# A change to a kernel

A Trainium2 kernel in raw Bass. Each change is traced through the code before it is run; then its result is given, and at the end why.

## The inputs

From the reference program:

~~~python
D_MODEL = 1024
BATCH = 1
SEQ = 512
DEPTH = 2
CTX_LEN = 256
GRID_W = 64
HEAD_DIM = 64
N_GROUPS = 4
GROUP_HEADS = D_MODEL // (N_GROUPS * HEAD_DIM)
GW = GROUP_HEADS * HEAD_DIM
D_MIX = N_GROUPS * GW
DIFF_HALF = HEAD_DIM // 2
Q_BLOCK = 128
ROPE_BASE = 10000.0
DECAY_LORA = 64
ICLR_LORA = 64
GATE_LORA = 128
RWKV_GN_EPS = 64e-5
RWKV_COLS = 3 * GW + 2 * DECAY_LORA + 2 * ICLR_LORA + GATE_LORA
GDN_CONV = 3
GDN_CHUNK = 64
GDN_COLS = 4 * GW + 4 * GROUP_HEADS
WIN_H = 8
WIN_W = 16
ATTN_COLS = 3 * GW
IN_COLS = ATTN_COLS + RWKV_COLS + GDN_COLS + ATTN_COLS
PEER_HEADS = 8
PEER_KEYS = 128
PEER_EXPERTS = PEER_KEYS * PEER_KEYS
PEER_QDIM = 256
PEER_HALF = PEER_QDIM // 2
PEER_TOPK = 16
PEER_BLOCK = 128
DN_ALPHA = (2 * DEPTH) ** 0.25
DN_BETA = (8 * DEPTH) ** -0.25
LN_EPS = 1e-5
kernel_name = 'hybrid_diffusion_parallel_groups_peer'
F32 = jnp.float32
~~~

The reference program's inputs, by name, type and shape:

~~~text
x: float32 [1, 512, 1024]
c: float32 [1, 1024]
ctx: float32 [1, 256, 1024]
c_ctx: float32 [1024]
w_ada: float32 [2, 1024, 6144]
b_ada: float32 [2, 6144]
w_in: float32 [2, 1024, 3728]
w_out: float32 [2, 1024, 1024]
ln_mix_g: float32 [2, 1024]
ln_mix_b: float32 [2, 1024]
ln_ffn_g: float32 [2, 1024]
ln_ffn_b: float32 [2, 1024]
diff_lam: float32 [2, 4, 32]
diff_norm_g: float32 [2, 64]
rwkv_mu: float32 [2, 2, 1152]
rwkv_w0: float32 [2, 2, 256]
rwkv_w2: float32 [2, 2, 64, 256]
rwkv_a0: float32 [2, 2, 256]
rwkv_a2: float32 [2, 2, 64, 256]
rwkv_g2: float32 [2, 128, 256]
rwkv_kk: float32 [2, 256]
rwkv_ka: float32 [2, 256]
rwkv_rk: float32 [2, 4, 64]
rwkv_ln_g: float32 [2, 256]
rwkv_ln_b: float32 [2, 256]
gdn_conv: float32 [2, 3, 768]
gdn_a_log: float32 [2, 2, 4]
gdn_dt_bias: float32 [2, 2, 4]
gdn_norm_g: float32 [2, 64]
nat_rpb: float32 [2, 4, 15, 31]
peer_wq: float32 [2, 1024, 2048]
peer_keys: float32 [2, 8, 2, 128, 128]
peer_u: float32 [2, 16384, 1024]
peer_v: float32 [2, 16384, 1024]
~~~

## The kernel

This version passes the check below. Parts that the changes do not touch are left out, as marked.

~~~python
from contextlib import ExitStack, contextmanager
import numpy as np
import concourse.bass as bass
import concourse.mybir as mybir
F32 = mybir.dt.float32
U32 = mybir.dt.uint32
ALU = mybir.AluOpType
ACT = mybir.ActivationFunctionType
X = mybir.AxisListType.X
P = 128
D = 1024
SEQ = 512
CTX = 256
TOK = CTX + SEQ
TILES = TOK // P
# ... lines 16 to 18 left out
HD = 64
HEADS = 4
GW = HEADS * HD
# ... lines 22 to 36 left out
C = 64
# ... lines 38 to 40 left out
PH, PK, TOPK = 8, 128, 16
EXPERTS = PK * PK
SLOTS = PH * TOPK
# ... lines 44 to 49 left out
def constants():
# ... lines 51 to 65 left out
    rope = np.zeros((2, TOK, HD), np.float32)
# ... lines 67 to 74 left out
    c["k_rope"] = np.ascontiguousarray(rope.reshape(2, TILES, P, HD).transpose(1, 2, 0, 3))
# ... lines 76 to 92 left out
def stage(nc, *names, pool_dmas=False):
    with ExitStack() as es:
        sems = [es.enter_context(nc.semaphore(n)) for n in names]
# ... lines 96 to 144 left out
def ada_stage(nc, t, s, consts):
    rounds = 2
    with ExitStack() as es:
# ... lines 148 to 152 left out
        ps = es.enter_context(psum(nc, 0, "ada_ps", [P, rounds, 512]))
        with stage(nc, "cond_in", "zeroed", "bias_in", "silu_done", "round_done", "row_done", "rows_out", "w0_in", "w1_in") as \
# ... lines 155 to 177 left out
            def _(act):
                act.wait_ge(zeroed, 1)
                act.wait_ge(cond_in, 16)
                act.activation(cond[:, :, 0:2], cc[:], ACT.Silu).then_inc(silu_done, 1)
# ... lines 182 to 197 left out
def attention_stages(nc, l, t, s, consts):
    with ExitStack() as es:
        sb = lambda n, sh: es.enter_context(sbuf(nc, l, n, sh))
        b = {"qA": sb("at_qA", [P, 2, TOK]), "kA": sb("at_kA", [P, 2, TOK]), "qD": sb("at_qD", [P, 2, TOK]),
             "kD": sb("at_kD", [P, 2, TOK]), "vA": sb("at_vA", [P, TILES, GW]), "vD": sb("at_vD", [P, TILES, GW]),
             "lam": sb("at_lam", [P, 8]), "g": sb("at_g", [P, HD])}
        qk_stage(nc, l, t, s, b, consts)
        attend_stage(nc, l, t, s, b, consts)
def qk_stage(nc, l, t, s, b, consts):
    with ExitStack() as es:
        sb = lambda n, sh: es.enter_context(sbuf(nc, l, "qk_" + n, sh))
        a, d, tab, rot, t2 = [[sb(f"{n}{u}", sh) for u in range(2)]
                              for n, sh in (("a", [P, 512]), ("d", [P, 512]), ("tab", [P, 2, HD]), ("rot", [P, 512]), ("t2", [P, 512]))]
        lv, pr, lam = sb("lv", [P, 4, 32]), sb("lv_prod", [P, 2, 32]), b["lam"]
        ps = es.enter_context(psum(nc, l, "qk_ps", [P, 2, 2, 4, P]))
# ... lines 213 to 215 left out
        with stage(nc, "in0", "in1", "v_in", "lv_in", "rot_ready", "tr_done", "copied", "dots_ready", "exps_ready", "dve_step") as \
# ... lines 217 to 219 left out
            def _(sp):
                for i in range(TILES):
# ... lines 222 to 230 left out
                for v, col in (("vA", COL_A), ("vD", COL_D)):
                    for first, last in ((0, CTX_TILES), (CTX_TILES, TILES)):
# ... lines 233 to 236 left out
            def _(v):
                link = chained(v, dve_step)
                for i in range(TILES):
# ... lines 240 to 257 left out
            def _(pe):
                for i in range(TILES):
# ... lines 260 to 271 left out
            def _(act):
                for i in range(TILES):
                    cols = slice(i * P, (i + 1) * P)
                    for n, (bank, q, k) in enumerate(((1, "qD", "kD"), (0, "qA", "kA"))):
                        act.wait_ge(tr_done, 2 * i + n + 1)
                        act.activation(b[q][:, :, cols], ps[:, i % 2, bank, 0:2], ACT.Copy, scale=HD ** -0.5 if q == "qD" else 1.0).then_inc(copied, 1)
                        act.activation(b[k][:, :, cols], ps[:, i % 2, bank, 2:4], ACT.Copy).then_inc(copied, 1)
                act.wait_ge(dots_ready, 1)
                act.activation(lam[:, 4:6], lam[:, 2:4], ACT.Exp).then_inc(exps_ready, 1)
def attend_stage(nc, l, t, s, b, consts):
    tiles = list(range(CTX_TILES, TILES)) + (list(range(CTX_TILES)) if l + 1 < DEPTH else [])
# ... lines 283 to 290 left out
    with ExitStack() as es:
        sb = lambda n, sh: es.enter_context(sbuf(nc, l, "at_" + n, sh))
        eA, eD = [[sb(f"{n}{u}", sh) for u in range(2)] for n, sh in (("eA", [P, 2, TOK]), ("eD", [P, TOK]))]
        pA, pD = [[sb(f"{n}{u}", [P, TOK]) for u in range(2)] for n in ("pA", "pD")]
        ptA, ptD = [[sb(f"{n}{u}", [P, TILES, P]) for u in range(2)] for n in ("ptA", "ptD")]
        sA, sD = [[sb(f"{n}{u}", [P, 4, 2]) for u in range(2)] for n in ("sA", "sD")]
        bias = [sb(f"bias{u}", [P, HEADS, SEQ]) for u in range(2)]
        o, sq, r = sb("o", [P, TILES, 2, GW]), sb("sq", [P, TILES, GW]), sb("r", [P, 3, TILES * HEADS])
# ... lines 299 to 301 left out
        ps = es.enter_context(psum(nc, l, "at_ps", [P, 8, 512]))
# ... lines 303 to 305 left out
        TURN, OUT = 6, 7
        with stage(nc, "scoreA_done", "scoreD_done", "expA_done", "expD_done", "maxA_ready", "maxD_ready", "probsA_ready", "probsD_ready", "bias0_in", "bias1_in",
# ... lines 308 to 369 left out
            def _(pe):
                def score_A(x):
# ... lines 372 to 374 left out
                    for c0 in range(0, keys_of(x), 512):
                        c1 = min(keys_of(x), c0 + 512)
                        for u in range(2):
                            at = 64 * (h % 2) + 32 * u
                            mm = pe.matmul(slotsA[:, u, c0:c1], b["qA"][at:at + 32, h // 2, i * P:(i + 1) * P], b["kA"][at:at + 32, h // 2, c0:c1], start=True, stop=True)
                            if c1 == keys_of(x):
                                mm.then_inc(scoreA_done, 1)
                def score_D(x):
                    i, h = pairs[x]
                    at = 64 * (h % 2)
                    if x:
                        pe.wait_ge(expD_done, x)
                    for c0 in range(0, keys_of(x), 512):
                        c1 = min(keys_of(x), c0 + 512)
                        mm = pe.matmul(slotD[:, c0:c1], b["qD"][at:at + 64, h // 2, i * P:(i + 1) * P], b["kD"][at:at + 64, h // 2, c0:c1], start=True, stop=True)
                    mm.then_inc(scoreD_done, 1)
                def turn(x, g, k):
# ... lines 392 to 396 left out
                    for kt in range(first, end):
                        tr = pe.transpose(ps[:, TURN, (kt - first) * P:(kt - first + 1) * P], (pA, pD)[g][x % 2][:, kt * P:(kt + 1) * P], consts["ident"][:])
                    tr.then_inc(turned, 1)
                def weigh(x, g):
# ... lines 401 to 406 left out
                    for kt in range(nk):
                        mm = pe.matmul(ps[:, OUT, g * GW + h * HD:g * GW + (h + 1) * HD], pt[:, kt, :], v[:, kt, h * HD:(h + 1) * HD], start=(kt == 0), stop=(kt == nk - 1))
# ... lines 409 to 445 left out
            def _(act):
# ... lines 447 to 459 left out
                def keep_turned(x, g):
                    if x >= 2:
                        act.wait_ge(av_done, 2 * (x - 2) + g + 1)
                    for k, (first, end) in enumerate(groups_of(x)):
                        act.wait_ge(turned, turn_at[(x, g, k)] + 1)
                        act.activation((ptA, ptD)[g][x % 2][:, first:end].rearrange("p k n -> p (k n)"), ps[:, TURN, 0:(end - first) * P], ACT.Copy).then_inc(pt_ready, 1)
# ... lines 466 to 481 left out
            def _(v):
# ... lines 483 to 524 left out
                def squares(m):
# ... lines 526 to 529 left out
                    link(v.tensor_reduce(r[:, 2, cols], sq[:, first:end].rearrange("p n (h e) -> p (n h) e", e=HD), X, ALU.add))
                    v.tensor_scalar(r[:, 0, cols], r[:, 2, cols], 1.0 / HD, NORM_EPS, ALU.mult, ALU.add).then_inc(sq_ready, 1)
                def normed(m):
                    first, end = BATCHES[m]
                    cols = slice(first * HEADS, end * HEADS)
                    heads = lambda x: x.rearrange("p n (h e) -> p n h e", e=HD)
                    v.wait_ge(root_done, m + 1)
                    link(v.reciprocal(r[:, 2, cols], r[:, 1, cols]))
                    link(v.tensor_tensor(heads(sq[:, first:end]), heads(o[:, first:end, 0]),
                                         r[:, 2, cols].rearrange("p (n h) -> p n h", h=HEADS).unsqueeze(3).to_broadcast([P, end - first, HEADS, HD]), ALU.mult))
                    v.tensor_tensor(o[:, first:end, 0].rearrange("p n (h e) -> p n h e", e=HD), heads(sq[:, first:end]),
                                    b["g"][:].unsqueeze(1).unsqueeze(1).to_broadcast([P, end - first, HEADS, HD]), ALU.mult).then_inc(o_ready, 1)
                for x in range(NX + 2):
                    if x >= 2 and x % HEADS == 1:
                        keep_out((x - 2) // HEADS)
                        if x == HEADS * BATCHES[0][1] + 1:
                            squares(0)
                    if x < NX:
                        max_A(x)
                    if 1 <= x <= NX:
                        probs_D(x - 1)
                    if x < NX:
                        max_D(x)
                        probs_A(x)
                    if x == 0 and later:
                        v.wait_ge(ab_in, 16 * (1 + 4 * DEPTH))
                        for m, (ll, a) in enumerate(later):
                            if a in (1, 4):
                                link(v.tensor_scalar(arow[:, m], arow[:, m], 1.0, None, ALU.add))
                    if x == HEADS * BATCHES[0][1] + 2:
                        normed(0)
                squares(1)
                normed(1)
def head_bc(x):
    return x.unsqueeze(2).to_broadcast(list(x.shape) + [HD])
def by_head(x):
    return x.rearrange("p (h e) -> p h e", e=HD)
def heads_of(x):
# ... lines 568 to 574 stand in the diff
    if l + 1 == DEPTH and i < CTX_TILES:
        for a, b in UNREAD:
            if a <= first < b:
                first = min(b, end)
            if a < end <= b:
                end = max(a, first)
    return first - col, end - col
def projection_order():
    jobs = [("norm", i, h) for i in range(2) for h in range(2)]
    load = 0
    for tiles in ((0, 1), (2, 3), (4, 5)):
        for n in range(len(SCAN_CHUNKS)):
            jobs += [("scan", i, n, load) for i in tiles]
            if tiles == (0, 1) and n < 4:
                jobs += [("norm", 2 + n, h) for h in range(2)]
            load += 1
    for n in range(len(ATTN_CHUNKS)):
        jobs += [("attn", i, n, load) for i in range(TILES)]
        load += 1
    return jobs, load
def inflow_stage(nc, l, t, s, consts):
    W, V = RWKV_COLS, GDN_QKV
    ND = 2 * HEADS
    NO = 3
    jobs, n_loads = projection_order()
    chunk_of = lambda job: (SCAN_CHUNKS if job[0] == "scan" else ATTN_CHUNKS)[job[2]]
    products = [r for r, job in enumerate(jobs) if job[0] != "norm"]
    order_of = {r: n for n, r in enumerate(products)}
    last_of = {jobs[r][3]: r for r in products}
    load_chunk = {jobs[r][3]: chunk_of(jobs[r]) for r in products}
    norm_job = {job[1:]: r for r, job in enumerate(jobs) if job[0] == "norm"}
    def needed(i):
        last = 1 if i < CTX_TILES else min(i + 1, TILES - 1)
        return max(order_of[r] for r in products if jobs[r][0] == "scan" and jobs[r][1] <= last)
    with ExitStack() as es:
        sb = lambda n, sh: es.enter_context(sbuf(nc, l, "pp_" + n, sh))
        uT, w = sb("uT", [P, KT, TOK]), [sb(f"win{u}", [P, KT, WCHUNK]) for u in range(2)]
        o = [sb(f"pout{u}", [P, WCHUNK]) for u in range(NO)]
        h, mod = [sb(f"h{u}", [P, D]) for u in range(2)], sb("mod", [P, 2, D])
        stats, mv = [sb(f"stats{u}", [P, 2, 6]) for u in range(2)], [sb(f"mv{u}", [P, 8]) for u in range(2)]
        mu, w2, a2, g2 = sb("mu", [P, 3, W]), sb("w2", [P, 2, GW]), sb("a2", [P, 2, GW]), sb("g2", [P, GW])
        w0, a0, kk_g, ka_g, rk_g = sb("w0", [P, 2 * GW]), sb("a0", [P, 2 * GW]), sb("kkg", [P, GW]), sb("kag", [P, GW]), sb("rkg", [P, GW])
        raw, f, fp, fn = sb("raw", [P, W]), sb("f", [P, W]), sb("fp", [P, W]), sb("fn", [P, W])
        low, lowT = sb("low", [P, 2, P]), sb("lowT", [P, 3, P])
        wr, ar, sg, ex, av = [sb(n, [P, 2, GW]) for n in ("wr", "ar", "sg", "ex", "av")]
        e_in, e_neg, e_ex, dec = [sb(n, [P, 2, GW]) for n in ("ein", "eneg", "eex", "dec")]
        kk, sq, kd, kka = sb("kk", [P, GW]), sb("sq", [P, GW]), sb("kd", [P, 2, GW]), sb("kka", [P, 2, GW])
        n4 = sb("n4", [P, 4, HEADS])
        out, post, rks = sb("out", [P, 2, 2, 5, 2, HD]), sb("post", [P, 2, GW]), sb("rks", [P, 2, GW])
        cw, alog, dtb = sb("cw", [P, 3, V]), sb("alog", [P, ND]), sb("dtb", [P, ND])
# ... lines 625 to 631 stand in the diff
        over_dir = lambda x: x.unsqueeze(1).to_broadcast([P, 2, GW])
        quantity = lambda o, d, n: o[:, d, :, n].rearrange("p b a e -> p a b e")
        x, neg, ax, u8, den, z, z2, acc, top, g, gap, beta, egc, egap, bg = [x8[:, k, :] for k in range(15)]
        names = ["h0_in", "h1_in", "mod_in", "mod_free", "var_ready", "std_ready", "u_ready", "ring_done", "ring_kept", "w0_in", "w1_in", "gone0", "gone1", "gone2",
                 "zeroed", "params_in", "mid", "alog_ready", "tile_in", "tile_gone",
                 "f_ready", "low_ready", "low_done", "lowT_ready", "raw_done", "raw_ready", "gates_ready", "g_copied", "sums_done", "ex_ready", "exps_ready",
                 "sq_ready", "root_ready", "dve_step", "out_ready", "stored", "abs_ready", "exp_ready", "g_ready", "gsums_done", "conv_ready", "qkv_ready",
                 "gate_ready", "beta_ready", "gsq_ready", "groot_ready", "dec_ready", "gexps_ready", "gout_ready"]
        with stage(nc, *names, pool_dmas=True) as (block, *sems):
            (h0_in, h1_in, mod_in, mod_free, var_ready, std_ready, u_ready, ring_done, ring_kept, w0_in, w1_in, gone0, gone1, gone2,
             zeroed, params_in, mid, alog_ready, tile_in, tile_gone,
             f_ready, low_ready, low_done, lowT_ready, raw_done, raw_ready, gates_ready, g_copied, sums_done, ex_ready, exps_ready,
             sq_ready, root_ready, dve_step, out_ready, stored, abs_ready, exp_ready, g_ready, gsums_done, conv_ready, qkv_ready,
             gate_ready, beta_ready, gsq_ready, groot_ready, dec_ready, gexps_ready, gout_ready) = sems
            h_in, w_in, gone = (h0_in, h1_in), (w0_in, w1_in), (gone0, gone1, gone2)
            @block.sync
            def _(sp):
                wv = t["w_in"][l].rearrange("(k p) n -> p k n", p=P)
                def load_h(i):
                    if i >= 2:
                        sp.wait_ge(ring_done, norm_job[(i - 2, 1)] + 1)
                    sp.dma_start(h[i % 2][:], s["h"][i]).then_inc(h_in[i % 2], 16)
                def load_mod(i):
                    if i:
                        sp.wait_ge(mod_free, i)
# ... lines 657 to 675 left out
                sp.wait_ge(zeroed, 2)
                for d in range(2):
                    for dst, src in ((w2, "rwkv_w2"), (a2, "rwkv_a2")):
                        loads.append((dst[d * LORA:(d + 1) * LORA, d, :], t[src][l, d]))
                for dst, src in loads:
                    sp.dma_start(dst, src).then_inc(params_in, 16)
                for n in range(2, n_loads):
                    load_weights(n)
                    if n in (2, 3):
                        load_h(n + 2)
                for i in range(TILES):
                    sp.wait_ge(tile_gone, i + 1)
            @block.gpsimd
            def _(pool):
                pool.memset(w2[:], 0.0).then_inc(zeroed, 1)
                pool.memset(a2[:], 0.0).then_inc(zeroed, 1)
                def store_chunks(dst, src, i, back):
                    for d, tile in ((0, i), (1, back)):
                        for half in range(2):
                            pool.dma_start(dst[tile, half, d].rearrange("b t q a e -> t b (q a e)"),
                                           src[half * C:(half + 1) * C, d].rearrange("t b q a e -> t b (q a e)")).then_inc(stored, 16)
                for i in range(TILES):
                    back = (i + 4) % TILES + CTX_TILES
                    pool.wait_ge(dec_ready, i + 1)
                    for d, tile in ((0, i), (1, back)):
                        for half in range(2):
# ... lines 702 to 708 stand in the diff
                    pool.wait_ge(out_ready, i + 1)
                    store_chunks(s["rw"], out, i, back)
                    pool.dma_start(s["rwpost"][i], post[:]).then_inc(stored, 16)
                    pool.wait_ge(gout_ready, i + 1)
                    store_chunks(s["gd"], gout, i, back)
                    pool.wait_ge(stored, 16 * 16 * (i + 1))
                    pool.sem_inc(tile_gone, 1)
            @block.tensor
            def _(pe):
                def turn(r):
                    i, half = jobs[r][1:]
                    pe.wait_ge(u_ready, i + 1)
                    for k in range(4):
                        kk_ = 4 * half + k
                        tr = pe.transpose(ps[:, RING_AT + r % 4, k * P:(k + 1) * P], h[i % 2][:, kk_ * P:(kk_ + 1) * P], consts["ident"][:])
                    tr.then_inc(ring_done, 1)
                def product(r):
                    i, n, load = jobs[r][1:]
                    lo, hi = read_columns(l, i, *chunk_of(jobs[r]))
                    pe.wait_ge(w_in[load % 2], 16 * (load // 2 + 1))
                    pe.wait_ge(ring_kept, norm_job[(i, 1)] + 1)
                    for k in range(KT):
                        mm = pe.matmul(ps[:, RING_AT + r % 4, lo:hi], uT[:, k, i * P:(i + 1) * P], w[load % 2][:, k, lo:hi], start=(k == 0), stop=(k == KT - 1))
                    mm.then_inc(ring_done, 1)
                def turn_low(i):
                    pe.wait_ge(low_ready, 2 * i + 2)
                    if i:
                        pe.wait_ge(g_copied, i)
                    for n, src in enumerate((low[:, 0], f[:, 3 * GW + P:3 * GW + 2 * P], low[:, 1])):
                        tr = pe.transpose(ps[:, TURN, n * P:(n + 1) * P], src, consts["ident"][:])
                    tr.then_inc(low_done, 1)
                def widen(i):
# ... lines 741 to 748 left out
                    pe.matmul(ps[:, TURN, 0:GW], lowT[:, 2], g2[:], start=True, stop=True).then_inc(raw_done, 1)
# ... lines 750 to 763 left out
                for r in range(len(jobs) + 8):
# ... lines 765 to 768 left out
                    for i, at in enumerate(PREP_AT):
                        if r == at + 2:
                            turn_low(i)
                        if r == at + 3:
                            widen(i)
                        if r == at + 4:
# ... lines 775 to 777 left out
            def _(act):
# ... lines 779 to 781 left out
                def keep(r):
                    act.wait_ge(ring_done, r + 1)
                    if jobs[r][0] == "norm":
                        i, half = jobs[r][1:]
                        act.activation(uT[:, 4 * half:4 * half + 4, i * P:(i + 1) * P], ps[:, RING_AT + r % 4].rearrange("p (k n) -> p k n", k=4), ACT.Copy).then_inc(ring_kept, 1)
# ... lines 787 to 791 left out
                        act.wait_ge(gone[m % NO], 16 * (m // NO))
                    act.activation(o[m % NO][:, lo:hi], ps[:, RING_AT + r % 4, lo:hi], ACT.Copy).then_inc(ring_kept, 1)
                    act.wait_ge(ring_kept, r + 1)
                    act.dma_start(s["p"][p_row(i):p_row(i) + P, col + lo:col + hi], o[m % NO][:, lo:hi]).then_inc(gone[m % NO], 16)
                def load_tile(i):
                    last = needed(i)
                    for k in range(NO):
                        act.wait_ge(gone[k], 16 * len([m for m in range(last + 1) if m % NO == k]))
                    if i:
                        act.wait_ge(beta_ready, i)
                        act.wait_ge(gate_ready, i)
                        act.wait_ge(conv_ready, i)
                    rows = lambda shift: slice(p_row(i) + shift, p_row(i) + shift + P)
                    for dst, src in ((raw, s["p"][rows(0), COL_B:COL_B + W]), (gf, s["p"][rows(0), COL_C:COL_C + GDN_COLS]),
                                     (fp, s["p"][rows(-1), COL_B:COL_B + W]), (fn, s["p"][rows(1), COL_B:COL_B + W]),
                                     (gfp, s["p"][rows(-1), COL_C:COL_C + V]), (gfn, s["p"][rows(1), COL_C:COL_C + V])):
                        act.dma_start(dst[:], src).then_inc(tile_in, 16)
                def squash(i):
                    act.wait_ge(tile_in, 96 * (i + 1))
                    act.wait_ge(abs_ready, i + 1)
                    act.activation(u8, ax, ACT.Exp, scale=-1.0).then_inc(exp_ready, 1)
                def lows(i):
                    act.wait_ge(f_ready, i + 1)
                    act.activation(low[:, 0], f[:, 3 * GW:3 * GW + P], ACT.Tanh).then_inc(low_ready, 1)
                    act.activation(low[:, 1], f[:, 3 * GW + 2 * P:3 * GW + 3 * P], ACT.Sigmoid).then_inc(low_ready, 1)
                    act.activation(beta, gf[:, 4 * GW + ND:4 * GW + 2 * ND], ACT.Sigmoid).then_inc(beta_ready, 1)
# ... lines 818 to 826 stand in the diff
                    act.wait_ge(raw_ready, 2 * i + 1)
                    act.activation(flat(sg), flat(wr), ACT.Sigmoid).then_inc(gates_ready, 1)
                    act.wait_ge(raw_ready, 2 * i + 2)
                    act.activation(flat(av), flat(ar), ACT.Sigmoid).then_inc(gates_ready, 1)
                    act.wait_ge(raw_done, 3 * i + 3)
                    act.activation(post[:, 1], ps[:, TURN, 0:GW], ACT.Copy).then_inc(g_copied, 1)
                    act.wait_ge(sq_ready, i + 1)
                    act.activation(n4[:, 2, :], n4[:, 1, :], ACT.Sqrt).then_inc(root_ready, 1)
                    act.wait_ge(gsq_ready, i + 1)
                    act.activation(n8[:, 2, :], n8[:, 1, :], ACT.Sqrt).then_inc(groot_ready, 1)
                def decays(i):
                    act.wait_ge(dec_ready, i + 1)
                    act.activation(egc, cols[:, 0], ACT.Exp).then_inc(gexps_ready, 1)
                    act.activation(egap, gap, ACT.Exp).then_inc(gexps_ready, 1)
                    act.wait_ge(ex_ready, i + 1)
                    act.activation(flat(e_in), ps[:, RAW_W, :], ACT.Exp, scale=DECAY).then_inc(exps_ready, 1)
                    act.activation(flat(e_neg), ps[:, RAW_W, :], ACT.Exp, scale=-DECAY).then_inc(exps_ready, 1)
                    act.activation(flat(e_ex), flat(ex), ACT.Exp, scale=DECAY).then_inc(exps_ready, 1)
                    act.wait_ge(sums_done, 2 * i + 2)
                    act.activation(flat(dec), ps[:, RAW_A, :], ACT.Exp, scale=DECAY).then_inc(exps_ready, 1)
                root(0)
                root(1)
                for r in range(len(jobs) + 8):
                    for i in range(2, TILES):
                        if r == max(4, norm_job[(i - 2, 1)] + 2):
                            root(i)
                    for i, at in enumerate(PREP_AT):
                        if r == at + 2:
                            lows(i)
                        if r == at + 4:
                            sigmoids(i)
                        if r == at + 5:
                            decays(i)
# ... lines 860 to 866 stand in the diff
                        if r == at + 1:
# ... lines 868 to 874 stand in the diff
            @block.vector
            def _(v):
                link = chained(v, dve_step)
                def norm(i):
                    hh, m = h[i % 2], mv[i % 2]
                    v.wait_ge(h_in[i % 2], 16 * (i // 2 + 1))
                    ln_first(v, link, hh, stats[i % 2], m, var_ready)
                    v.wait_ge(mod_in, 16 * (1 + (i >= CTX_TILES)))
                    ln_last(v, link, hh[:], hh[:], m, std_ready, i + 1)
                    link(v.tensor_tensor(hh[:], hh[:], mod[:, 1, :], ALU.mult))
                    link(v.tensor_tensor(hh[:], hh[:], mod[:, 0, :], ALU.add))
                    v.sem_inc(u_ready, 1)
                    v.sem_inc(mod_free, 1)
                def prepare(i):
                    r, k, val = f[:, 0:GW], f[:, GW:2 * GW], f[:, 2 * GW:3 * GW]
                    v.wait_ge(tile_in, 96 * (i + 1))
                    link(v.tensor_tensor(x, gf[:, 4 * GW:4 * GW + ND], dtb[:], ALU.add))
                    link(v.tensor_scalar(neg, x, -1.0, None, ALU.mult))
                    v.tensor_tensor(ax, x, neg, ALU.max).then_inc(abs_ready, 1)
                    v.tensor_scalar(top, x, 0.0, None, ALU.max)
                    if i:
                        v.wait_ge(low_done, i)
                    v.tensor_tensor(f[:], raw[:], mu[:, 1], ALU.mult)
                    v.tensor_tensor(fp[:], fp[:], mu[:, 0], ALU.mult)
                    link(v.tensor_tensor(fn[:], fn[:], mu[:, 2], ALU.mult))
                    link(v.tensor_tensor(f[:], f[:], fp[:], ALU.add))
                    link(v.tensor_tensor(f[:], f[:], fn[:], ALU.add))
                    v.sem_inc(f_ready, 1)
                    v.tensor_tensor(qkv[:], gf[:, 0:V], cw[:, 1], ALU.mult)
# ... lines 904 to 909 left out
                    link(v.tensor_reduce(n4[:, 0, :], by_head(sq[:]), X, ALU.add))
                    v.tensor_scalar(n4[:, 1, :], n4[:, 0, :], NORM_EPS, None, ALU.add).then_inc(sq_ready, 1)
# ... lines 912 to 926 left out
                    v.wait_ge(raw_done, 3 * i + 2)
                    v.tensor_tensor(flat(ar), ps[:, RAW_A, :], a0[:], ALU.add).then_inc(raw_ready, 1)
                    v.wait_ge(qkv_ready, i + 1)
                    link(v.tensor_tensor(gsq[:], qkv[:, 0:2 * GW], qkv[:, 0:2 * GW], ALU.mult))
                    link(v.tensor_reduce(n8[:, 0, :], by_head(gsq[:]), X, ALU.add))
                    v.tensor_scalar(n8[:, 1, :], n8[:, 0, :], NORM_EPS, None, ALU.add).then_inc(gsq_ready, 1)
                    v.wait_ge(gsums_done, i + 1)
                    if i:
                        v.wait_ge(tile_gone, i)
                    link(v.tensor_copy(cols[:], ps[:, GSUMS, 0:2 * ND].rearrange("p (a n) -> p a n", a=2)))
                    for ww in range(2):
                        for b in range(2):
                            v.tensor_copy(cols_b[:, b].rearrange("p (d w a) -> p d w a", d=2, w=2)[:, :, ww, :],
                                          cols[:, ww].rearrange("p (d a b) -> p d a b", d=2, a=2)[:, :, :, b])
                    v.tensor_tensor(gap, cols[:, 1], cols[:, 0], ALU.subtract).then_inc(dec_ready, 1)
                    v.wait_ge(root_ready, i + 1)
                    link(v.reciprocal(n4[:, 3, :], n4[:, 2, :]))
                    link(v.tensor_tensor(by_head(kk[:]), by_head(kk[:]), head_bc(n4[:, 3, :]), ALU.mult))
                    v.wait_ge(sums_done, 2 * i + 1)
                    v.wait_ge(gates_ready, 2 * i + 2)
                    v.tensor_tensor(flat(ex), ps[:, RAW_W, :], flat(sg), ALU.subtract).then_inc(ex_ready, 1)
                    v.tensor_tensor(kka[:], av[:], over_dir(kk[:]), ALU.mult)
                    link(v.scalar_tensor_tensor(kd[:], av[:], -1.0, over_dir(ka_g[:]), ALU.add, ALU.mult))
                    link(v.scalar_tensor_tensor(kd[:], kd[:], 1.0, over_dir(k), ALU.add, ALU.mult))
                    v.tensor_tensor(rks[:, 0], r, rk_g[:], ALU.mult)
                    link(v.tensor_tensor(sq[:], kd[:, 0], kd[:, 1], ALU.add))
                    link(v.tensor_tensor(rks[:, 1], rks[:, 0], sq[:], ALU.mult))
                    link(v.tensor_reduce(n4[:, 0, :], by_head(rks[:, 1]), X, ALU.add))
                    v.tensor_tensor(by_head(post[:, 0]), by_head(val), head_bc(n4[:, 0, :]), ALU.mult)
                    for d in range(2):
                        v.tensor_copy(quantity(out, d, 4), heads_of(val))
                    v.wait_ge(exps_ready, 4 * i + 4)
                    for d in range(2):
                        v.tensor_tensor(quantity(out, d, 0), heads_of(e_ex[:, d]), heads_of(kk[:]), ALU.mult)
                        v.tensor_tensor(quantity(out, d, 1), heads_of(e_neg[:, d]), heads_of(kka[:, d]), ALU.mult)
                        v.tensor_tensor(quantity(out, d, 2), heads_of(e_neg[:, d]), heads_of(kd[:, d]), ALU.mult)
                        last = v.tensor_tensor(quantity(out, d, 3), heads_of(e_in[:, d]), heads_of(r), ALU.mult)
                    v.wait_ge(g_copied, i + 1)
                    link(last)
                    v.sem_inc(out_ready, 1)
                    v.wait_ge(groot_ready, i + 1)
                    link(v.reciprocal(n8[:, 3, :], n8[:, 2, :]))
                    link(v.tensor_scalar(n8[:, 3, 0:HEADS], n8[:, 3, 0:HEADS], HD ** -0.5, None, ALU.mult))
                    link(v.tensor_tensor(by_head(qkv[:, 0:2 * GW]), by_head(qkv[:, 0:2 * GW]), head_bc(n8[:, 3, :]), ALU.mult))
                    v.wait_ge(gexps_ready, 2 * i + 2)
                    v.wait_ge(beta_ready, i + 1)
                    link(v.tensor_tensor(bg, beta, egc, ALU.mult))
                    gq, gk, gval = [qkv[:, m * GW:(m + 1) * GW] for m in range(3)]
                    for d in range(2):
                        hs = slice(d * HEADS, (d + 1) * HEADS)
                        for n, (src, by) in enumerate(((gk, bg), (gk, beta), (gk, None), (gq, None), (gq, egc), (gk, egap), (gval, beta))):
                            if by is None:
                                last = v.tensor_copy(quantity(gout, d, n), heads_of(src))
                            else:
                                last = v.tensor_tensor(quantity(gout, d, n), heads_of(src), heads_bc(by[:, hs]), ALU.mult)
                    link(last)
                    v.wait_ge(gate_ready, i + 1)
                    v.sem_inc(gout_ready, 1)
                for i in range(TILES):
# ... lines 986 to 990 left out
                for i in range(TILES):
# ... lines 992 to 995 left out
def chunk_stage(nc, l, t, s, consts):
# ... lines 997 to 999 left out
    with ExitStack() as es:
        sb = lambda n, sh: es.enter_context(sbuf(nc, l, "ch_" + n, sh))
        near, joins, eye = sb("near", [P, 2, 2, C]), sb("joins", [P, 6, 2, C]), sb("eye", [P, C])
        nat = [[sb(f"nat{k}_{u}", [P, 2, NQ[k] + 1, 2, HD]) for u in range(SLOTS_IN)] for k in range(2)]
# ... lines 1004 to 1006 left out
        at = [sb(f"at{k}", [P, N4, C]) for k in range(2)]
# ... lines 1008 to 1015 left out
        st, rhs, nn = [[sb(f"{n}{k}", [P, N4, HD]) for k in range(2)] for n in ("st", "rhs", "nn")]
        oo = [sb(f"oo{u}", [P, 2, N4, HD]) for u in range(2)]
        ps = es.enter_context(psum(nc, l, "ch_ps", [P, 8, 2, N4, C]))
# ... lines 1019 to 1034 left out
        with stage(nc, *names, *[f"nat_in{u}" for u in range(SLOTS_IN)]) as (block, *sems):
# ... lines 1036 to 1040 left out
            rhs_ready, nn_ready, st_ready, stored = (rhs0_ready, rhs1_ready), (nn0_ready, nn1_ready), (st0_ready, st1_ready), (stored0, stored1)
# ... lines 1042 to 1048 left out
            def _(sp):
# ... lines 1050 to 1062 left out
                def store(c):
# ... lines 1064 to 1068 left out
                    for k in range(2):
                        for b in range(2):
                            for d, place in ((0, c), (1, back)):
                                sp.dma_start(s["scan"][k, d, place].rearrange("t (a b e) -> b t a e", a=2, b=2)[b],
                                             half(oo[n % 2], b)[:, k, 2 * d:2 * d + 2]).then_inc(stored[n % 2], 16)
# ... lines 1074 to 1084 left out
                for u in range(2):
                    sp.wait_ge(stored[u], 16 * 8 * (len(kept) // 2))
            @block.gpsimd
            def _(pool):
# ... lines 1089 to 1091 left out
                for c in range(CHUNKS):
                    for lev in range(6):
                        for k in range(2):
# ... lines 1095 to 1098 left out
                            pool.tensor_tensor(by_pair(m[k][c % 2][:, lev]), by_pair(at[k][:]), over_pairs(joins[:, lev]), ALU.mult).then_inc(m_ready, 1)
# ... lines 1100 to 1252 left out
            def _(act):
                def keep_turned(c, g):
# ... lines 1255 to 1257 left out
                    act.activation(tp[g][c % 3][:], ps[:, A_BANKS[(0, 2, 0, 2, 1)[g]], 0:len(PAIRS[g])], ACT.Copy).then_inc(t_copied, 1)
                def keep_xy(c, lev):
                    for k in range(2):
                        act.wait_ge(xy_done[k], STEPS * c + lev)
                        act.activation(xy[k][:], ps[:, B_BANK[k]], ACT.Copy).then_inc(xy_ready[k], 1)
# ... lines 1263 to 1274 left out
                def keep_right(c):
                    act.wait_ge(rhs_done, 2 * c + 1)
                    act.activation(rhs[0][:], ps[:, S_BANK[0], 0], ACT.Copy).then_inc(rhs_ready[0], 1)
                def keep_solution(c):
                    act.wait_ge(n_done, 2 * c + 1)
                    act.activation(nn[0][:], ps[:, S_BANK[0], 0], ACT.Copy, scale=-1.0).then_inc(nn_ready[0], 1)
                def keep_outputs(c):
                    if c in kept:
                        n = kept.index(c)
                        if n >= 2:
                            act.wait_ge(stored[n % 2], 16 * 8 * (n // 2))
                        act.wait_ge(o_done, n + 1)
                        act.activation(oo[n % 2][:], ps[:, O_BANK], ACT.Copy).then_inc(o_ready, 1)
# ... lines 1288 to 1316 left out
            def _(v):
# ... lines 1318 to 1333 left out
                def near_decayed(c):
# ... lines 1335 to 1337 left out
                    v.tensor_copy(at[0][:], ps[:, A_BANKS[1], 0]).then_inc(at0_ready, 1)
                    v.wait_ge(dd_ready, 2 * c + 1)
                    v.tensor_tensor(at[1][:], ps[:, A_BANKS[1], 1], dd_a[:], ALU.mult).then_inc(at1_ready, 1)
# ... lines 1341 to 1381 left out
                def state(c):
                    v.wait_ge(ds_done, 2 * c + 1)
                    link(v.tensor_tensor(st[0][:], st[0][:], ps[:, S_BANK[0], 0], ALU.add))
                    v.tensor_tensor(st[0][:], st[0][:], head_bc(dec_in[c % SLOTS_IN][:]), ALU.mult).then_inc(st_ready[0], 1)
                    v.wait_ge(dec_ready, c + 1)
                    v.wait_ge(ds_done, 2 * c + 2)
                    link(v.tensor_tensor(st[1][:], st[1][:], head_bc(dec1[c % 3][:]), ALU.mult))
# ... lines 1389 to 1428 left out
def outflow_stage(nc, l, t, s, b, w, w_in, wq, consts):
    tiles = list(range(l * CTX_TILES, TILES))
# ... lines 1431 to 1433 left out
    with ExitStack() as es:
        sb = lambda n, sh: es.enter_context(sbuf(nc, l, "mx_" + n, sh))
        lg, lb, gg, g, bb, gate = sb("lg", [P, GW]), sb("lb", [P, GW]), sb("gg", [P, HD]), sb("g", [P, D]), sb("b", [P, D]), sb("gate", [P, D])
# ... lines 1437 to 1440 left out
        ps = es.enter_context(psum(nc, l, "mx_ps", [P, 8, 512]))
        mix_bank = lambda j: (6, 0)[j % 2]
        mixed = lambda j: ps[:, mix_bank(j):mix_bank(j) + 2].rearrange("p a b -> p (a b)")
        names = ["wq_in", "once_in", "keys_in", "y0_in", "y1_in", "h0_in", "h1_in", "gate_in", "po_var", "po_root", "y_ready", "turn_done", "yT_ready", "mix_done", "mix_free", "z_var", "z_std",
                 "z_ready", "stored"]
        with stage(nc, *names, *ROUTE_SEMS) as (block, *sems):
            (wq_in, once_in, keys_in, y0_in, y1_in, h0_in, h1_in, gate_in, po_var, po_root, y_ready, turn_done, yT_ready, mix_done, mix_free, z_var, z_std,
             z_ready, stored, *rs) = sems
# ... lines 1449 to 1452 left out
            def _(sp):
                def load_y(j):
# ... lines 1455 to 1462 left out
                    sp.dma_start(rp[u][:], s["rwpost"][i]).then_inc(y_in[u], 16)
                    sp.dma_start(gp[u][:], s["gdpost"][i]).then_inc(y_in[u], 16)
                    for col in (0, 3 * GW):
                        sp.dma_start(y[u][:, col:col + GW], s["y"][i * P:(i + 1) * P, col:col + GW]).then_inc(y_in[u], 16)
                def load_h(j):
                    if j >= 2:
                        sp.wait_ge(stored, 16 * (j - 1))
# ... lines 1470 to 1476 left out
                def store(j):
                    sp.wait_ge(z_ready, j + 1)
                    sp.dma_start(s["h"][tiles[j]], z[j % 2][:]).then_inc(stored, 16)
# ... lines 1480 to 1499 left out
                sp.wait_ge(stored, 16 * NT)
# ... lines 1501 to 1538 left out
            def _(act):
# ... lines 1540 to 1545 left out
                def turned_y(j):
                    if j >= 2:
                        act.wait_ge(mix_done, j - 1)
                    for h in range(2):
                        act.wait_ge(turn_done, 2 * j + h + 1)
                        act.activation(yT[j % 2][:, 4 * h:4 * h + 4, :].rearrange("p k n -> p (k n)"), ps[:, 4 + h], ACT.Copy).then_inc(yT_ready, 1)
# ... lines 1552 to 1575 left out
            def _(v):
                link = chained(v, r["q"]["dve_step"])
                def po_first(j):
# ... lines 1579 to 1583 left out
                    link(v.tensor_reduce(q[:, 0, 0:HEADS], by_head(yb), X, ALU.add))
                    link(v.tensor_scalar(q[:, 0, 0:HEADS], q[:, 0, 0:HEADS], 1.0 / HD, None, ALU.mult))
                    link(v.tensor_tensor(by_head(yb), by_head(yb), head_bc(q[:, 0, 0:HEADS]), ALU.subtract))
                    link(v.tensor_tensor(sq[:], x[:, :, 0], x[:, :, 0], ALU.mult))
                    link(v.tensor_reduce(q[:, 1, :], sq[:].rearrange("p k (h e) -> p (k h) e", e=HD), X, ALU.add))
                    link(v.tensor_scalar(q[:, 2, 0:HEADS], q[:, 1, 0:HEADS], 1.0 / HD, GN_EPS, ALU.mult, ALU.add))
                    v.tensor_scalar(q[:, 2, HEADS:], q[:, 1, HEADS:], 1.0 / HD, NORM_EPS, ALU.mult, ALU.add).then_inc(po_var, 1)
                def po_last(j):
# ... lines 1592 to 1598 left out
                    link(v.tensor_tensor(x[:, :, 0].rearrange("p k (h e) -> p k h e", e=HD), x[:, :, 0].rearrange("p k (h e) -> p k h e", e=HD),
                                         q[:, 4, :].rearrange("p (k h) -> p k h", k=2).unsqueeze(3).to_broadcast([P, 2, HEADS, HD]), ALU.mult))
# ... lines 1601 to 1603 left out
                    link(v.tensor_tensor(by_head(yc), by_head(yc), gg[:].unsqueeze(1).to_broadcast([P, HEADS, HD]), ALU.mult))
# ... lines 1605 to 1669 left out
    sb = lambda n, sh, dt=F32: es.enter_context(sbuf(nc, l, "ro_" + n, sh, dt))
# ... lines 1671 to 1681 left out
    b, q, ps, n = r["b"], r["q"], r["ps"], p - r["first"]
# ... lines 1683 to 1691 left out
    b, q, ps, n, banks = r["b"], r["q"], r["ps"], p - r["first"], r["q_banks"]
# ... lines 1693 to 1707 left out
    b, q, ps, n, banks = r["b"], r["q"], r["ps"], p - r["first"], r["s_banks"]
# ... lines 1709 to 1719 left out
def route_turned(act, r, p, h):
    b, q, n = r["b"], r["q"], p - r["first"]
    act.wait_ge(q["tr_done"], 2 * n + h + 1)
    act.activation(b["tbT"][:, 4 * h:4 * h + 4, :].rearrange("p k n -> p (k n)"), r["ps"][:, r["tr_banks"][h]], ACT.Copy).then_inc(q["tbT_ready"], 1)
def route_keep_queries(act, r, p, g):
# ... lines 1725 to 1728 left out
    act.activation(b["qT"][:, g % 2].rearrange("p k n -> p (k n)"), r["ps"][:, banks[g % len(banks)]], ACT.Copy).then_inc(q["q_ready"], 1)
def route_keep_scores(act, r, p, g):
# ... lines 1731 to 1734 left out
    act.activation(b["sc"][:, 4 * g:4 * g + 4, :].rearrange("p k n -> p (k n)"), r["ps"][:, banks[g % len(banks)]], ACT.Copy).then_inc(q["s_ready"], 1)
# ... lines 1736 to 1754 left out
def route_step(v, link, r, p, n):
# ... lines 1756 to 1774 left out
    elif n < 32:
        x, step = (n - 26) // 3, (n - 26) % 3
        eq = cand[:].rearrange("p h k n -> p (h k) n")
        if step == 0:
            at = posf[:, x].rearrange("p h k -> p (h k)").unsqueeze(2).to_broadcast([P, SLOTS, TOPK])
            link(v.tensor_tensor(eq, at, b["iota"][:].unsqueeze(1).to_broadcast([P, SLOTS, TOPK]), ALU.is_equal))
# ... lines 1781 to 1798 left out
def peer_stage(nc, l, t, s, b, wq, consts):
    tiles = list(range(l * CTX_TILES, TILES))
# ... lines 1801 to 1805 left out
    with ExitStack() as es:
        sb = lambda n, sh, dt=F32: es.enter_context(sbuf(nc, l, "pe_" + n, sh, dt))
# ... lines 1808 to 1813 left out
        ps = es.enter_context(psum(nc, l, "pe_ps", [P, 8, 512]))
        y_bank = lambda p: 4 + 2 * (p % 2)
        y_of = lambda p: ps[:, y_bank(p):y_bank(p) + 2].rearrange("p a b -> p (a b)")
        names = ["const_in", "dots_done", "pe_used", "gelu_done", "w_ready", "diag_ready", "res_in", "gate_in", "y_var", "y_std", "z_ready", "stored"]
        with stage(nc, *names, *[f"row_in{k}" for k in range(RING)], *ROUTE_SEMS, pool_dmas=True) as (block, *sems):
            const_in, dots_done, pe_used, gelu_done, w_ready, diag_ready, res_in, gate_in, y_var, y_std, z_ready, stored = sems[:12]
# ... lines 1820 to 1837 left out
            def _(sp):
# ... lines 1839 to 1847 left out
                def post_loads(p):
                    if p:
                        sp.wait_ge(stored, 16 * p)
# ... lines 1851 to 1853 left out
                def store(p):
                    sp.wait_ge(z_ready, p + 1)
                    sp.dma_start(s["h"][tiles[p]], z[:]).then_inc(stored, 16)
# ... lines 1857 to 1866 left out
                sp.wait_ge(stored, 16 * NT)
# ... lines 1868 to 1890 left out
            def _(act):
# ... lines 1892 to 1894 left out
                def weight(n):
# ... lines 1896 to 1900 left out
                    act.activation(wts[p % 2][:, col], wts[p % 2][:, col], ACT.Copy, scale=gates[p % 2][:, col]).then_inc(w_ready, 1)
# ... lines 1902 to 1904 left out
                    act.activation(diag[:, n % DIAGS, :], consts["ident"][:], ACT.Copy, scale=wts[p % 2][:, col]).then_inc(diag_ready, 1)
# ... lines 1906 to 1923 left out
            def _(v):
# ... lines 1925 to 1930 left out
                def post(p, part):
# ... lines 1932 to 1948 left out
                for step in range(N):
                    p, k = step // SLOTS, step % SLOTS
                    dot(step)
                    if p and 3 <= k < 6:
                        post(p - 1, k - 3)
                    if p and 7 <= k < 10:
                        post(p - 1, k - 4)
# ... lines 1956 to 1962 left out
                for part in range(6):
                    post(NT - 1, part)
# ... lines 1965 to 1988 left out
def build(nc, t, out):
    with ExitStack() as es:
        dram = lambda n, s: nc.dram_tensor(n, s, F32, kind="Internal").ap()
        s = {
            "cond": dram("cond_dram", (P, KT, 32)),
            "h": dram("h_dram", (TILES + 1, P, D)),
# ... lines 1995 to 1997 left out
            "rw": dram("rw_dram", (2 * TILES, 2, 2, 2, C, 5, 2, HD)),
            "rwdec": dram("rwdec_dram", (2 * TILES * 2, 2, GW)),
            "rwpost": dram("rwpost_dram", (TILES, P, 2, GW)),
            "gd": dram("gd_dram", (2 * TILES, 2, 2, 2, C, 7, 2, HD)),
            "gdcol": dram("gdcol_dram", (2 * TILES * 2, 2, 2, C, HEADS)),
            "gdpost": dram("gdpost_dram", (TILES, P, GW)),
# ... lines 2004 to 2011 left out
        load_once(nc, [(consts["ident"][:], t["k_ident"]), (consts["sums"][:], t["k_sums"]), (consts["rows"][:], t["k_rows"]),
                       (s["h"][0:CTX_TILES].rearrange("i p n -> (i p) n"), t["ctx"]),
                       (s["h"][CTX_TILES:TILES].rearrange("i p n -> (i p) n"), t["x"]),
                       (s["h"][TILES], t["x"][0:P]),
# ... lines 2016 to 2028 left out
        load_once(nc, [(out, s["h"][CTX_TILES:TILES].rearrange("i p n -> (i p) n"))])
# ... lines 2030 to 2062 left out
~~~

## The check

Each version is built for the chip and then run in the instruction-level simulator with its race detector on. The run must end, and the outputs must be finite and agree with the reference within bounds. A version can fail by a data race, a semaphore race, a deadlock, NaN or inf, wrong values, a read of memory that it has not written, or a refusal by the build. The simulator fills memory that was never written with NaN and refuses most reads of bytes that still belong to an earlier tile. The race detector takes semaphore waits and drains, with what follows from them, as order. Queue order serves between TensorE's matmuls and transposes, except in the row-tile case below; on another engine it does not order a compute instruction's write after an earlier compute instruction's read, whatever the distance. It also counts as data races, when nothing orders them, two engines on one PSUM bank and 32-partition quadrant, reads included; two matmuls from different row tiles of one tiling mode into one bank and quadrant; and two Pool instructions in which different Q7 cores both read or both write the same 16 partitions, the cores being counted from each operand's start partition. A wait on an engine's compute instruction covers its earlier compute instructions. Most reads of SBUF or PSUM bytes last written under another tensor's name are refused, padding included.

## Change 1, to the kernel above

~~~diff
--- before.py
+++ after.py
@@ -568,7 +568,8 @@
     return x.rearrange("p (a b e) -> p a b e", a=2, b=2)
 def heads_bc(x):
     return x.rearrange("p (a b) -> p a b", a=2).unsqueeze(3).to_broadcast([P, 2, 2, HD])
-PREP_AT = (23, 29, 35, 43, 49, 55)
+PREP_AT = (25, 30, 37, 44, 50, 56)
+TILE_AT = (22, 27, 32, 42, 46, 52)
 UNREAD = [(COL_A, COL_A + GW), (COL_B, COL_B + GW), (COL_B + 3 * GW + 4 * LORA, COL_C + GW), (COL_D, COL_D + GW)]
 def read_columns(l, i, col, wide):
     first, end = col, col + wide
@@ -625,7 +626,7 @@
         gf, gfp, gfn = sb("gf", [P, GDN_COLS]), sb("gfp", [P, V]), sb("gfn", [P, V])
         qkv, gsq, n8 = sb("qkv", [P, V]), sb("gsq", [P, 2 * GW]), sb("n8", [P, 4, ND])
         x8, cols, cols_b = sb("x8", [P, 16, ND]), sb("cols", [P, 2, ND]), sb("cols_b", [P, 2, ND])
-        gout, gpost = sb("gout", [P, 2, 2, 7, 2, HD]), sb("gpost", [P, GW])
+        gout, gpost = sb("gout", [P, 2, 2, 7, 2, HD]), sb("gpost", [P, 2, GW])
         ps = es.enter_context(psum(nc, l, "pp_ps", [P, 8, 512]))
         RING_AT, TURN, RAW_W, RAW_A, GSUMS = 4, 0, 1, 2, 3
         flat = lambda x: x[:].rearrange("p a b -> p (a b)")
@@ -702,7 +703,7 @@
                             pool.dma_start(s["gdcol"][tile * 2 + half, d].rearrange("b t m -> t b m"),
                                            cols_b[half * C:(half + 1) * C, :, 4 * d:4 * d + 4]).then_inc(stored, 16)
                     pool.wait_ge(gate_ready, i + 1)
-                    pool.dma_start(s["gdpost"][i], gpost[:]).then_inc(stored, 16)
+                    pool.dma_start(s["gdpost"][i], gpost[:, i % 2]).then_inc(stored, 16)
                     pool.wait_ge(exps_ready, 4 * i + 4)
                     for d, tile in ((0, i), (1, back)):
                         pool.dma_start(s["rwdec"][tile * 2:tile * 2 + 2, d], dec[0:C + 1:C, d, :]).then_inc(stored, 16)
@@ -818,9 +819,9 @@
                 def gates(i):
                     act.wait_ge(low_done, i + 1)
                     act.activation(lowT[:], ps[:, TURN, 0:3 * P].rearrange("p (a b) -> p a b", a=3), ACT.Copy).then_inc(lowT_ready, 1)
-                    if i:
-                        act.wait_ge(tile_gone, i)
-                    act.activation(gpost[:], gf[:, 3 * GW:4 * GW], ACT.Silu).then_inc(gate_ready, 1)
+                    if i >= 2:
+                        act.wait_ge(tile_gone, i - 1)
+                    act.activation(gpost[:, i % 2], gf[:, 3 * GW:4 * GW], ACT.Silu).then_inc(gate_ready, 1)
                     act.wait_ge(conv_ready, i + 1)
                     act.activation(qkv[:], qkv[:], ACT.Silu).then_inc(qkv_ready, 1)
                 def sigmoids(i):
@@ -860,7 +861,7 @@
                     if r < len(jobs):
                         keep(r)
                     for i, at in enumerate(PREP_AT):
-                        if i == 0 and r == at - 1:
+                        if i == 0 and r == TILE_AT[0]:
                             act.wait_ge(params_in, 16 * 17)
                             act.activation(alog[:], alog[:], ACT.Exp).then_inc(alog_ready, 1)
                             load_tile(0)
@@ -868,7 +869,7 @@
                             squash(i)
                         if r == at + 2:
                             gates(i)
-                        if i + 1 < TILES and r == max(at + 3, PREP_AT[i + 1] - 2):
+                        if i + 1 < TILES and r == TILE_AT[i + 1]:
                             load_tile(i + 1)
                 for k in range(NO):
                     act.wait_ge(gone[k], 16 * len([m for m in range(len(products)) if m % NO == k]))
~~~

### Trace

1. The diff, hunk by hunk.
 - PREP_AT changes from (23,29,35,43,49,55) to (25,30,37,44,50,56), and TILE_AT = (22,27,32,42,46,52) is new.
 - `gpost` grows from [P, GW] to [P, 2, GW], which adds 1 KiB per partition.
 - The Pool store of `gdpost` reads `gpost[:, i % 2]`.
 - `gates(i)` on ScalarE drops `tile_gone >= i` for i>=1. It takes `tile_gone >= i - 1` for i>=2 and writes slot i % 2.
 - `load_tile(0)` is issued at TILE_AT[0], and `load_tile(i+1)` at TILE_AT[i+1].

2. Job numbering. RWKV_COLS is 1152 and GDN_COLS is 1040, together 2192 columns. The SCAN_CHUNKS line is left out; five chunks of at most 512 fit the passing schedule. Jobs 0..3 are norms. The first pair then takes 10 scans and 8 norms, r=4..21. Pair (2,3) takes r=22..31 and pair (4,5) takes r=32..41. The old `load_tile(0)` at 23-1=22 sits just after job 21, which fits.

3. Can `load_tile` wait on `gone` for a store that ScalarE itself issues later? That would hang. `needed(0)` and `needed(1)` end at r=21, with loads at 22 and 27. `needed(2)` covers tile 3, r=31, with the load at 32. `needed(3)` covers tile 4's last scan, r=40, with the load at 42. `needed(4)` and `needed(5)` cover r=41, with loads at 46 and 52. `keep(r)` stands before the load in the loop body, so every store has been issued first.

4. Are the other waits of `load_tile(i+1)` met by earlier ScalarE work? It waits `beta_ready`, `gate_ready` and `conv_ready` at i+1. `gates(0)` is at 27 and `load_tile(1)` at 27; the `gates` branch precedes the load in one pass of the inner loop, and `lows(0)` is earlier still. Likewise 32/32 for tile 1, 39 against 42 for tile 2, 46/46 for tile 3, and 52/52 for tile 4. `gates(i)` already waits `conv_ready >= i + 1`. No self-wait arises here.

5. Does an earlier load overwrite `raw`, `gf`, `fp`, `fn`, `gfp` or `gfn` while they are still read? `beta_ready` covers the Sigmoid read of `gf`, and `gate_ready` covers the Silu read. `conv_ready` covers VectorE's convolution and its earlier instructions, the `x` and `f` arithmetic among them. The waits are the same ones as before the move, so the loads stay ordered. `tile_in` rises past 96*(i+1) only after `squash(i)` at at+1 and VectorE's own wait, which precedes `conv_ready`.

6. Spacing of preparations. The smallest gap is 25 to 30. `decays(0)` is at 30 and `squash(1)` at 31, so VectorE can finish `prepare(0)` before ScalarE waits for `abs_ready >= 2`. PE has `widen(0)` at 28, the at+4 work at 29 and `turn_low(1)` at 32. The gaps 7, 7, 6 and 6 are looser. The last `decays(5)` is at 61; with four attention chunks len(jobs) is 66 and the loop runs to 73. No cycle shows.

7. Is the doubled `gpost` correctly reused? Tile 0 writes slot 0 and tile 1 slot 1, neither waiting. Tile 2 writes slot 0 after `tile_gone >= 1`, which Pool raises after `stored >= 256`, hence after tile 0's store landed. Tile 5 writes slot 1 after `tile_gone >= 4`, which includes tile 3. Pool reads the slot after `gate_ready >= i + 1`. The slice is a contiguous 256-element row on all partitions, so the operands are legal. The total SBUF sum cannot be formed from the printed lines, and 1 KiB is little growth.

8. The removed `tile_gone >= i` may also have covered other ScalarE writes that followed it in queue order. Going through several of them for tile i:
 - `qkv` Silu in place: VectorE copies it into `gout`, and no printed Pool store reads `qkv`.
 - `sg` and `av`: no printed Pool store reads them.
 - `dec` in `decays(i)`: Pool stores it to `rwdec`. `decays` waits `dec_ready >= i + 1`, and VectorE raises that after its own `v.wait_ge(tile_gone, i)`. This one remains ordered.
 - `post[:, 1]` in `sigmoids(i)`: Pool stores it with `pool.dma_start(s["rwpost"][i], post[:])`.

9. The last item at i=1. ScalarE runs `gates(1)` at r=32, now with no `tile_gone` wait because 1 < 2. `sigmoids(1)` at r=34 waits `raw_ready >= 3`, `raw_ready >= 4` and `raw_done >= 6`, then issues `act.activation(post[:, 1], ps[:, TURN, 0:GW], ACT.Copy)`. The buffer `post` is [P, 2, GW] with a single copy, and tile 0's DMA reads all of it.

10. Could `raw_ready >= 4` carry the store's completion? VectorE's `tensor_tensor(flat(ar), ...)` raises it. The printed `if i: v.wait_ge(tile_gone, i)` comes later, after the `gsq` work and `gsums_done`. Thus VectorE reaches `raw_ready = 4` without that wait. VectorE had finished `prepare(0)` and raised `out_ready` to 1, but that only permits Pool to issue the DMA. It says nothing of its completion.

11. Could `raw_done >= 6` carry it? PE's `widen(1)` depends on `lowT_ready`, whose ScalarE copy stands before the changed wait, and the printed part of PE waits on `u_ready`, `w_in`, `low_ready`, `g_copied` and ring semaphores. Lines 741-748, and VectorE's 904-909 and 912-926, are left out. The printed lines show no `tile_gone` wait reaching the producers of these semaphores, and the printed VectorE wait would be redundant if an earlier one stood there.

12. Could an earlier ScalarE wait supply it? `load_tile(2)` at 32 waits `gone`, `beta_ready`, `gate_ready` and `conv_ready` only. `keep(r)` waits on ring and `gone` semaphores. None depends on `stored`. Formerly `gates(1)` with `tile_gone >= 1` was the edge that placed `post[:, 1]` after tile 0's `rwpost` read. At i=2 the new wait is `tile_gone >= 1`, while tile 1's store is the one to be protected, so the gap recurs up to i=5.

13. VectorE's own write, `post[:, 0]`, comes after its `tile_gone` wait and stays safe. The half written by ScalarE is alone exposed. The Trainium skill's DMA page says only the full completion count shows that a DMA is finished, so issuing the store gives no protection.

14. Weighing. The load moves and the `gpost` slots close. What remains is the unordered pair formed by Pool's DMA read of `post` for tile i-1 and ScalarE's write of `post[:, 1]` for tile i, first at i=1. A detector working from waits should report it whatever the timing. Mixed values in `rwpost` would be only a possible later symptom. The forecast is a data race in SBUF, with the left-out lines the one reservation.

Verdict before the run: it fails with a data race (chance of passing: 5 in 100).

### Result

The version failed with a data race.

~~~text
RaceCondition: Single-core race (core 0)
WRITE(pp_post0) without proper synchronization with prior op READ(pp_post0) that updates stored to 192, but this WRITE only waited on stored >= 0. The prior op is SDMA packets on SWDGE queue 0 (qPoolDynamic) engines 0,1,2,3,4,5,6,7,8,9,10,11,12,13,14,15 (#11 on engine 0).
Prior Instruction I-367 :  PL DMACopy out=[dt.float32@rwpost_dram_set:[[512, 128], [1, 512]]] in=[dt.float32@pp_post0_set:[[512, 128], [1, 512]]] queue=qPoolDynamic mode=Copy oob_is_err=True cce_op=AluOpType.bypass single_packet=False ant_dge_precooked=False  update:S[stored]+=16
Current Instruction I-1505 : ACT Activation wait:S[raw_done]>=6 out=[dt.float32@pp_post0_set+256:[[512, 128], [1, 256]]] in=[dt.float32@pp_ps0_set:[[4096, 128], [1, 256]], 0, 1, 0] func=ActivationFunctionType.Copy  update:S[g_copied]++1
~~~

## Trying a fix

Steps 9 to 12 found this fault. I-367 is tile 0's `rwpost` store, raising `stored` to 192; I-1505 is tile 1's `post[:, 1]` write, waiting only `raw_done` >= 6. A `tile_gone` wait directly before that write restores the lost edge and leaves `gates` free.

~~~diff
--- before.py
+++ after.py
@@ -831,4 +831,6 @@
                     act.activation(flat(av), flat(ar), ACT.Sigmoid).then_inc(gates_ready, 1)
                     act.wait_ge(raw_done, 3 * i + 3)
+                    if i:
+                        act.wait_ge(tile_gone, i)
                     act.activation(post[:, 1], ps[:, TURN, 0:GW], ACT.Copy).then_inc(g_copied, 1)
                     act.wait_ge(sq_ready, i + 1)
~~~

For tile i, `tile_gone >= i` follows completion of all of tile i-1's stores, so each `post[:, 1]` write follows the earlier DMA read. No space is added. The new risk is a cycle, but `decays(i - 1)` stands before `sigmoids(i)` and nothing else that tile i-1 needs from ScalarE comes later. Other ScalarE outputs read by Pool are already ordered. Left-out lines and the moved schedule leave a small doubt, so a pass is likely. Chance of passing: 89 in 100.

The patched version passed the check.

The pass confirms that the added wait orders the reported pair and that no second fault shows in the check; the patched version was not run on a chip. The patch cures the fault and keeps the load moves and both `gpost` slots. It gives up overlap between tile i-1's stores and tile i's `post[:, 1]` copy. "leaves `gates` free" is too wide: from i = 2 `gates` still waits `tile_gone >= i - 1`, now redundantly after `sigmoids(i - 1)`.

## Why change 1 failed

The rule, from the code and the message: a buffer may be rewritten by a compute instruction only after a wait or an explicit drain that covers the DMA reading it. In the passing kernel the `tile_gone` wait before the Silu also protected the single `post`, because ScalarE runs `sigmoids(i)` later.

A chip is exposed too: without that wait `rwpost` could take the next tile's gate. Actual corruption was not run.

The trace in hindsight. The forecast was right, by the real cause: steps 8 to 12 hold and decide the case. Step 2 assumed the number of scan chunks, and step 6 that of attention chunks; the lines that set them are left out. Step 11 could not see lines 741-748, 904-909 and 912-926; the message settles that nothing there orders the pair. The pass of the patched version settles, for this check, the doubts on the load moves (steps 3 to 6) and on space (step 7), with `post` still single. The recurrence up to i = 5 in step 12 follows from the code but is not named in the message.

To carry over. When a wait is removed or weakened, for example because one buffer gained a second slot, list every later write that the old wait also protected, on the same engine or through its semaphores. Check that each is still ordered after the DMA that last read its bytes, by a wait of its own or through another engine's semaphore, as `dec` is through `dec_ready`.
